# A change to a kernel

A Trainium2 kernel in raw Bass. Each change is traced through the code before it is run; then its result is given, and at the end why.

## The inputs

From the reference program:

~~~python
D_MODEL = 1024
BATCH = 1
SEQ = 256
DEPTH = 1
GRID_W = 64
CTX_LEN = 256
RMS_EPS = 1e-6
SHORT_CONV = 3
D_HYENA = 512
HYENA_ORDER = 2
HYENA_EMB_BANDS = 16
HYENA_EMB_DIM = 1 + 2 * HYENA_EMB_BANDS
HYENA_FILTER_HIDDEN = 64
HYENA_DECAY_TARGET = 1e-2
HYENA_MIN_DECAY = math.log(HYENA_DECAY_TARGET) / 1.5
HYENA_MAX_DECAY = math.log(HYENA_DECAY_TARGET) / 0.3
MLSTM_HEADS = 4
MLSTM_HEAD_DIM = 128
D_MLSTM = MLSTM_HEADS * MLSTM_HEAD_DIM
MLSTM_CHUNK = 128
N_BRANCHES = 2
HY_COLS = (HYENA_ORDER + 1) * D_HYENA
ML_COLS = 4 * D_MLSTM
GATE_COLS = 4 * MLSTM_HEADS
MERGE_COLS = N_BRANCHES * D_MODEL
ML_START = HY_COLS
GATE_START = ML_START + ML_COLS
MERGE_START = GATE_START + GATE_COLS
D_IN_PROJ = MERGE_START + MERGE_COLS
N_EXPERTS = 16
EC_CAPACITY_FACTOR = 2
D_FF_EXPERT = 2 * D_MODEL
DEPTH_2 = 2
HEAD_DIM = 64
NSA_HEADS = 8
NSA_KV_GROUPS = 2
NSA_HPG = NSA_HEADS // NSA_KV_GROUPS
MOBA_HEADS = 8
CMP_STRIDE = 16
CMP_LEN = 2 * CMP_STRIDE
CMP_HIDDEN = 128
def setup_inputs(seed=0):
    out = dict(first_inputs(seed))
    for name, value in second_inputs(seed + 1).items():
        if name != "x":
            out[name + "_2"] = value
    return out
def setup_inputs(seed=0):
    import zlib
    import numpy as np
    out = dict(_drawn_inputs(seed))
    spreads = {}
    factors = {'b_ada': 3.186,
     'norm_mix_g': 8.0,
     'norm_ffn_g': 7.249,
     'hy_f_b1': 8.0,
     'hy_f_w2': 2.831,
     'hy_f_b2': 7.142,
     'hy_f_w3': 2.928,
     'ml_norm_g': 42.67,
     'final_norm_g': 2.678,
     'norm_mix_2': 8.0,
     'norm_ffn_2': 6.531,
     'nsa_q_gain_2': 8.0,
     'nsa_k_gain_2': 8.0,
     'nsa_cmp_pe_2': 7.87,
     'moba_q_gain_2': 8.0,
     'moba_k_gain_2': 8.0}
    for name, (base, spread) in spreads.items():
        noise = np.random.default_rng([zlib.crc32(name.encode()), seed]).standard_normal(out[name].shape)
        drawn = base * np.exp(spread * noise) if base else spread * noise
        out[name] = __import__('jax').numpy.asarray(drawn.astype(out[name].dtype))
    for name, factor in factors.items():
        out[name] = (out[name] * factor).astype(out[name].dtype)
    return out
~~~

## The kernel

This version passes the check below. Parts that the changes do not touch are left out, as marked.

~~~python
from contextlib import ExitStack
import numpy as np
import concourse.bass as bass
from concourse import mybir
F32 = mybir.dt.float32
I32 = mybir.dt.int32
ALU = mybir.AluOpType
ACT = mybir.ActivationFunctionType
AX = mybir.AxisListType.X
P = 128
N = 256
NC = N // P
D = 1024
KD = D // P
EPS = 1e-6
# ... lines 16 to 18 left out
EXPERTS, CAP, FF1 = 16, 32, 2048
# ... lines 20 to 30 left out
        self.where, self.per, self.bank, self.loads, self.known = {}, {}, {}, {}, False
class Steps:
    def __init__(self, engine, k):
        self.engine, self.k, self.count, self.cur, self.now = engine, k, {}, None, None
    def stage(self, stage):
        self.cur = f"{stage}_{self.engine}"
        self.count.setdefault(self.cur, 0)
    def step(self, *names):
        self.count[self.cur] += 1
        self.now = (self.cur, self.count[self.cur])
        for n in names:
            self.k.book.where[n] = self.now
        return self.k.sem(self.cur), 1
    def last(self):
        return self.k.value(*self.now)
class Kernel:
    def __init__(self, nc, ctx, book):
        self.nc, self.ctx, self.book, self.sems, self.turn = nc, ctx, book, {}, None
# ... lines 49 to 58 left out
    def at(self, name, back=0):
        if not self.book.known:
            return self.value(*next(iter(self.book.where.values())), back)
        return self.value(*self.book.where[name], back)
    def value(self, sem, count, back=0):
        if not sem.startswith("expert_"):
            return self.sem(sem), count
        per = self.book.per.get(sem, 1)
# ... lines 67 to 69 left out
def view(t, off, parts, *dims):
    n = int(np.prod(dims))
    v = t[0:parts, off:off + n]
    if len(dims) == 2:
        return v.rearrange("p (a b) -> p a b", a=dims[0])
    if len(dims) == 3:
        return v.rearrange("p (a b c) -> p a b c", a=dims[0], b=dims[1])
    if len(dims) == 4:
        return v.rearrange("p (a b c d) -> p a b c d", a=dims[0], b=dims[1], c=dims[2])
    return v
def spread(ap, axis, n):
    u = ap.unsqueeze(axis)
    shape = list(u.shape)
    shape[axis] = n
    return u.broadcast_to(shape)
# ... lines 85 to 88 left out
def program(nc, ctx, A, out, book):
    K = Kernel(nc, ctx, book)
    at = K.at
    PE, AC, DV, SP = (Steps(n, K) for n in ("pe", "act", "dve", "sp"))
    def sb(name, n, parts=P):
        return ctx.enter_context(nc.sbuf_tensor(name, [parts, n], F32))
    ring = sb("ring", RING * TILE)
    xT = view(sb("xT", KD * N), 0, P, KD, N)
    hx = sb("hx", KD * 2 * N)
    scr = sb("scr", KD * 2 * N)
    mg = sb("mg", KD * 2 * N)
    arena = sb("arena", 24504)
    ident, ones = sb("ident", P), sb("ones", N)
# ... lines 102 to 104 left out
    banks = [ctx.enter_context(nc.psum_tensor(f"bank{i}", [P, 512], F32)) for i in range(8)]
# ... lines 106 to 111 left out
    c_mix, c_ffn, c_mln, c_fin, c_mix2, c_ffn2, c_bada = (C1[:, i:] for i in (0, 8, 16, 20, 28, 44, 60))
    adaX = [ada[:, 48 * i:48 * i + 48] for i in range(3)]
    adaC = ada[:, 144:160]
    gs = small[:, 0:8]
# ... lines 116 to 237 left out
    where = {key: i for i, (key, _) in enumerate(stream)}
# ... lines 239 to 257 left out
    turn = {"w": 0, "n": 6}
    def bank(pe, key):
        b = turn["w"] % turn["n"]
        turn["w"] += 1
        book.bank[key] = b
        return claim(pe, b, key)
    def bank_of(key):
        return banks[book.bank.get(key, 0)]
# ... lines 266 to 478 left out
    both = [(0, adaX[0]), (1, adaC)]
    adarow4 = arena[:, 23992:24504]
    LATER = ([("adaX0b", 16 + 16 * g, both[:1], c_bada) for g in range(2)]
# ... lines 482 to 484 left out
        stage = PE.cur
# ... lines 486 to 507 left out
        PE.cur = stage
# ... lines 509 to 539 left out
    def dve_later(v, g):
        name, first, outs, bias = LATER[g]
# ... lines 542 to 548 left out
        stage = PE.cur
# ... lines 550 to 559 left out
        PE.cur = stage
    def pe_late_turn(pe, g):
        stage = PE.cur
# ... lines 563 to 568 left out
        PE.cur = stage
# ... lines 570 to 590 left out
    def dve_stats_mean(v):
        DV.stage("stats")
        v.wait_ge(*at("stats"))
        v.tensor_scalar(st[:, 4:8], st[:, 0:4], 1.0 / D, EPS, ALU.mult, ALU.add).then_inc(*DV.step("stats mean"))
    def act_stats_root(act):
        AC.stage("stats")
        act.wait_ge(*at("stats mean"))
        act.activation(st[:, 4:8], st[:, 4:8], ACT.Sqrt).then_inc(*AC.step("stats root"))
    def dve_stats_scale(v):
        DV.stage("stats")
        v.wait_ge(*at("stats root"))
        v.reciprocal(st[:, 4:8], st[:, 4:8]).then_inc(*DV.step("stats scale"))
    def act_normed(act, key, src, i, read):
        AC.stage("stats")
        act.wait_ge(*at("stats scale"))
        act.wait_ge(*at(read))
        for c in range(NC):
            act.activation(src[:, c, :], src[:, c, :], ACT.Identity, scale=st[:, 4 + i + c:5 + i + c]).then_inc(
                *AC.step(f"{key} normed"))
    def act_modulate_c(act):
        AC.stage("norm")
        act.wait_ge(*at("gain c"))
        for k in range(KD):
            act.activation(hcx[:, k, 0:N], scrc[:, k, :], ACT.Identity, bias=adaC[:, k:k + 1],
                           scale=gsC[:, k:k + 1]).then_inc(*AC.step("hc done"))
    def dve_modulate_x(v):
        DV.stage("norm")
        v.wait_ge(*at("turnxn in3"))
        for k in range(KD):
            v.tensor_scalar(hcx[:, k, N:2 * N], scrx[:, k, :], gs[:, k:k + 1], adaX[0][:, k:k + 1], ALU.mult, ALU.add).then_inc(
                *DV.step("hx done"))
    def pe_turn_in(pe, key, src):
        PE.stage("turn")
        if key == "turnx":
            pe.wait_ge(*K.loaded("load_ident"))
            pe.wait_ge(*K.loaded("load_x"))
# ... lines 627 to 635 left out
    def act_turn_in(act, key, dst):
        AC.stage("turn")
        for kk in range(KD // 2):
            act.wait_ge(*at(f"full {key}{kk}"))
            b = bank_of(f"{key}{kk}")
            act.copy(dst[:, 2 * kk:2 * kk + 2, :], b[:, :].rearrange("p (a b) -> p a b", a=2)).then_inc(*AC.step(f"free {key}{kk}", f"{key} in{kk}"))
    def norm(key, src, n, dst, gain, shift, ready, given, sq, rs=None):
        rs = rs_ if rs is None else rs
        def pe_norm(pe):
            PE.stage("norm")
            pe.wait_ge(*at("ones"))
            b = bank(pe, key)
            for k in range(KD):
                pe.wait_ge(*at(f"{key} square{k}"))
                ins = pe.matmul(b[:, 0:n], ones[:, 0:P], sq[:, k, :], start=k == 0, stop=k == KD - 1)
            ins.then_inc(*PE.step(f"full {key}"))
        def act_squares(act):
            AC.stage("norm")
            for k in range(KD):
                act.wait_ge(*at(ready(k)))
                act.activation(sq[:, k, :], src[:, k, :], ACT.Square).then_inc(*AC.step(f"{key} square{k}"))
        def act_root(act):
            AC.stage("norm")
            act.wait_ge(*at(f"{key} mean"))
            act.activation(rs[:, 0:n], rs[:, 0:n], ACT.Sqrt).then_inc(*AC.step(f"{key} root"))
        def act_shift(act):
            AC.stage("norm")
            for k in range(KD):
                act.wait_ge(*at(f"{key} scaled{k}"))
                act.activation(dst[:, k, :], sq[:, k, :], ACT.Identity, bias=shift[:, k:k + 1]).then_inc(
# ... lines 666 to 671 left out
        def dve_mean(v):
# ... lines 673 to 675 left out
            v.tensor_scalar(rs[:, 0:n], b[:, 0:n], 1.0 / D, EPS, ALU.mult, ALU.add).then_inc(
                *DV.step(f"free {key}", f"{key} mean"))
        def dve_scale(v):
            DV.stage("norm")
            v.wait_ge(*at(f"{key} root"))
# ... lines 681 to 684 left out
            out_ = dst if shift is None else sq
            for k in range(KD):
                v.scalar_tensor_tensor(out_[:, k, :], src[:, k, :], gain[:, k:k + 1], rs[:, 0:n], ALU.mult,
                                       ALU.mult).then_inc(*DV.step(f"{key} scaled{k}"))
        def dve_norm(v):
            dve_mean(v)
            dve_scale(v)
# ... lines 692 to 747 stand in the diff
        for j in range(blocks):
            if j % per == 0:
                b = bank(pe, f"{key}{j // per}")
            o = (j % per) * n
            for k in range(KD):
                if fresh and j == 0:
                    pe.wait_ge(*at(f"{fresh} done{k}"))
                ins = pe.matmul(b[:, o:o + n], w[:, k, j * P:(j + 1) * P], h[:, k, :], start=k == 0, stop=k == KD - 1)
            if j % per == per - 1 or j == blocks - 1:
                ins.then_inc(*PE.step(f"full {key}{j // per}"))
        mark_used(pe, tkey)
    def pe_linear_tok(pe, key, tkey, h, fresh=None):
# ... lines 760 to 769 left out
    CONV = [("k", 0, c_bk, c_mlw[:, 4:], 8, N), ("k", 1, c_bk, c_mlw[:, 4:], 8, 64),
            ("q", 1, c_bq, c_mlw, 8, 64)] + [(f"hy{t}_", 1, c_bhy[:, 4 * t:], c_hyw[:, 4 * t:], 12, 64) for t in range(3)]
    wide_s = [view(scr, 1024 * i, P, 4, N) for i in range(4)]
# ... lines 773 to 777 left out
    def pe_seven_wide(pe, key):
# ... lines 779 to 781 left out
        def product(name, b, h, x, first=False):
            for j in range(2):
                o = b[:, j * 256:(j + 1) * 256]
                for k in range(4):
                    start = first and j == 0 and k == 0
                    if key == "k":
                        ins = pe.matmul(o, x[:, k, j * P:(j + 1) * P], h[:, k, :], start=start, stop=True, skip_group_check=True)
# ... lines 789 to 802 left out
        pe.wait_ge(*at(f"m1 copied {key}"))
# ... lines 804 to 913 left out
        stage = PE.cur
        PE.stage("project")
        pe_linear_T(pe, f"mergeA{t}_", f"merge1_{t}0", hcx[:, :, N:2 * N], N)
        PE.cur = stage
# ... lines 918 to 942 left out
    def act_conv(act, i):
        key, s, bias, _, _, _ = CONV[i]
# ... lines 945 to 994 left out
    def act_project(act):
# ... lines 996 to 1000 left out
        for key in "kv":
# ... lines 1002 to 1032 left out
        for i in range(2):
            act.wait_ge(*at(f"full o{i}"))
            b = bank_of(f"o{i}")
            for j in range(2):
                act.activation(sgo[:, 2 * i + j, :], b[:, j * N:(j + 1) * N], ACT.Sigmoid,
                                           bias=c_bo[:, 2 * i + j:2 * i + j + 1]).then_inc(*AC.step(f"free o{i}", "o ready"))
# ... lines 1039 to 1041 left out
    def act_merge_gates(act, t):
        stage = AC.cur
        AC.stage("project")
        for i in range(2):
            act.wait_ge(*at(f"full mergeA{t}_{i}"))
            b = bank_of(f"mergeA{t}_{i}")
            for j in range(2):
                blk = 4 * t + 2 * i + j
                act.activation(gates[:, blk % KD, blk // KD, :], b[:, j * N:(j + 1) * N], ACT.Sigmoid,
                               bias=c_bm[:, blk:blk + 1]).then_inc(*AC.step(f"free mergeA{t}_{i}", "gates0"))
        AC.cur = stage
# ... lines 1053 to 1095 left out
    def back(ap, d):
# ... lines 1097 to 1099 left out
        act.activation(r_t, r_t, ACT.Exp, scale=-1.0).then_inc(*AC.step("rows 2"))
# ... lines 1101 to 1218 left out
    def act_mlstm_head(act, h):
# ... lines 1220 to 1224 left out
        act.activation(U, U, ACT.Exp, scale=-1.0).then_inc(*AC.step(f"E{h}"))
        for d in range(2):
            act.activation(ai[:, d, :], b[:, d * N:(d + 1) * N], ACT.Exp, bias=m0c[:, h, d:d + 1],
                           scale=-1.0).then_inc(*AC.step(f"ai{h}", f"free Mb{h}"))
# ... lines 1229 to 1322 left out
    def act_hyena(act):
        AC.stage("hyena")
        act.wait_ge(*at("full S3"))
        for jj in range(2):
            act.wait_ge(*at(f"full yturn{jj}"))
            b = bank_of(f"yturn{jj}")
            act.copy(yaT[:, 2 * jj:2 * jj + 2, :], b[:, :].rearrange("p (j t) -> p j t", j=2)).then_inc(*AC.step(f"free yturn{jj}", "ya0"))
# ... lines 1330 to 1359 left out
    def mixer_out(p, wa, wb, wo, yb, ga, gate_ready):
# ... lines 1361 to 1376 left out
        def dve_out(v):
# ... lines 1378 to 1387 left out
            for t in range(2):
                for i in range(2):
# ... lines 1390 to 1392 left out
                    for j in range(2):
                        blk = 4 * t + 2 * i + j
                        v.scalar_tensor_tensor(xT[:, blk, :], b[:, j * N:(j + 1) * N], ga[:, 16 + blk:17 + blk],
                                                         xT[:, blk, :], ALU.mult, ALU.add).then_inc(*DV.step("free " + key, f"x mixed{p}", f"x mixed{p} {blk}"))
        return pe_out, dve_out
    def dve_gain(v, key, dst, gain, scale, *ready):
        v.wait_ge(*at("columns"))
        for step in ready:
            v.wait_ge(*at(step))
        v.scalar_tensor_tensor(dst, scale, 1.0, gain, ALU.add, ALU.mult).then_inc(*DV.step(key))
        v.wait_ge(*DV.last())
    e_wr = view(arena, 16384, P, KD, EXPERTS)
    e_iota, e_slot = arena[:, 16512:16544], arena[:, 16544:16545]
    e_aff = view(arena, 16548, P, NC, EXPERTS)
    e_pos = view(arena, 16580, P, NC, EXPERTS + 1)
    e_st = view(arena, 16614, P, 3, NC)
    e_top = arena[0:EXPERTS, 16620:16628]
    e_work = arena[0:EXPERTS, 16628:16884]
    e_sel = arena[0:EXPERTS, 16884:17140]
    e_row = arena[0:EXPERTS, 16628:17140]
    e_pa = arena[0:EXPERTS, 17140:17652]
    e_y = arena[:, 17652:18676]
    e_ps = view(arena, 18676, P, NC, CAP)
    e_xe = view(arena, 18740, P, KD, CAP)
    e_gx = arena[:, 18996:19252]
    e_t = arena[:, 19252:19508]
    e_G = arena[:, 19508:19764]
    e_h = arena[:, 19764:20276]
# ... lines 1421 to 1426 stand in the diff
    ring_of = {t: N_PRE + m for m, t in enumerate((5, 6, 7, 8, 10, 11))}
    def act_moe_loads(act):
        act.wait_ge(*at("full yturn1"))
        act.wait_ge(*at("ya0"))
        for dst, src in ((e_wr, A["w_router"][0].rearrange("(k p) n -> p k n", p=P)), (e_iota, A["k_iota"]),
                         (e_slot, A["k_slot"])):
            act.dma_start(dst, src).then_inc(*K.load("load_moe"))
    def pe_route(pe):
        PE.stage("route")
        turn["n"] = 4
        pe_late(pe, -2)
        pe.wait_ge(*K.loaded("load_moe"))
        b = bank(pe, "logits")
        for k in range(KD):
            pe.wait_ge(*at(f"h ffn0 done{k}"))
            ins = pe.matmul(b[0:EXPERTS, 0:N], e_wr[:, k, :], h2[:, k, :], start=k == 0, stop=k == KD - 1)
        ins.then_inc(*PE.step("full logits"))
        def tokens(c, i):
            b = bank(pe, f"htok{c}{i}")
            for j in range(4):
                ins = pe.transpose(b[:, j * P:(j + 1) * P], h2[:, 4 * i + j, c * P:(c + 1) * P], ident[:, :])
# ... lines 1448 to 1451 left out
        for c in range(NC):
            ins = pe.transpose(b[:, c * 16:(c + 1) * 16], e_work[:, c * P:(c + 1) * P], ident[0:16, 0:16])
# ... lines 1454 to 1459 left out
        for c in range(NC):
            ins = pe.transpose(b[0:EXPERTS, c * P:(c + 1) * P], e_aff[:, c, :], ident[:, :])
        ins.then_inc(*PE.step("full affT"))
        pe.wait_ge(*at("y zero"))
        for b in range(4, 8):
            key = f"moe{b}"
            pe.matmul(claim(pe, b, key)[:, :], e_y[:, 0:P], e_y[:, 0:512], start=True, stop=True,
                                   skip_group_check=True).then_inc(*PE.step("full " + key))
# ... lines 1468 to 1477 left out
        pe.wait_ge(*at("first slots"))
        claim(pe, 2, "expert bank2")
        pe_gather(pe, "first ")
        pe.wait_ge(*at("first rows"))
# ... lines 1482 to 1484 left out
    def pe_gather(pe, name):
# ... lines 1486 to 1489 left out
        ins.then_inc(*PE.step(f"{name}gathered"))
# ... lines 1491 to 1494 left out
    def act_route(act):
        act_late(act, -2)
        AC.stage("route")
        act.activation(e_warm[:, 0:1], ones[0:1, 0:1], ACT.Exp).then_inc(*AC.step())
# ... lines 1499 to 1504 left out
        for c in range(NC):
            for i in range(2):
                act.wait_ge(*at(f"full htok{c}{i}"))
                b = bank_of(f"htok{c}{i}")
                act.copy(e_htok[:, c, 512 * i:512 * i + 512], b[:, :]).then_inc(*AC.step(f"free htok{c}{i}", "h tokens"))
        act_late(act, -1)
        AC.stage("route")
        act.wait_ge(*at("first gathered"))
        act.copy(e_gx, banks[2][:, 0:256]).then_inc(*AC.step("first rows"))
    def dve_route(v):
        DV.stage("route")
        v.memset(e_y, 0.0).then_inc(*DV.step("y zero"))
# ... lines 1517 to 1519 left out
        v.tensor_copy(e_work, b[0:EXPERTS, 0:N]).then_inc(*DV.step("free logits", "logit rows"))
# ... lines 1521 to 1527 left out
        v.tensor_tensor(e_aff, e_aff, spread(e_st[:, 2, :], 2, EXPERTS), ALU.mult).then_inc(*DV.step("affinity"))
        v.wait_ge(*at("full affT"))
        b = bank_of("affT")
        v.tensor_copy(e_work, b[0:EXPERTS, 0:N]).then_inc(*DV.step())
# ... lines 1532 to 1543 left out
        v.tensor_scalar(e_pa[:, 0:N], e_work, 1.0, None, ALU.subtract).then_inc(*DV.step("slots"))
        v.tensor_copy(e_pa[:, N:2 * N], bank_of("affT")[0:EXPERTS, 0:N]).then_inc(*DV.step("free affT"))
        v.wait_ge(*K.loaded("load_moe"))
        v.wait_ge(*at("full postok"))
        b = bank_of("postok")
        v.tensor_copy(e_pos[:, :, 0:EXPERTS], b[:, 0:32].rearrange("p (c e) -> p c e", c=NC)).then_inc(*DV.step("free postok"))
        v.wait_ge(*DV.last())
        v.tensor_tensor(e_ps, spread(e_iota, 1, NC), e_pos[:, :, 0:1].broadcast_to([P, NC, CAP]), ALU.is_equal).then_inc(
            *DV.step("first slots"))
        dve_late(v, -2)
        dve_late(v, -1)
        DV.stage("route")
        v.wait_ge(*at("first turned"))
# ... lines 1557 to 1578 stand in the diff
                    return extra_of[t].rearrange("p (a b) -> p a b", a=a)
                if first:
                    n = ring_of[t]
                    pe.wait_ge(tile_sem(n), 16 * (n // RING + 1))
                else:
                    n = EXP0 + t
                    pe.wait_ge(tile_sem(n), i * (16 * N_EXP // RING) + 16 * (n // RING + 1))
                return place(n, P, a, b)
            pe.wait_ge(*at("xe", back=1))
            pe.wait_ge(*at("y copied", back=1))
            for s in range(2):
                for t in range(4):
                    w = tile(4 * s + t, 2, 4 * 512)
                    for kk in range(2):
                        for j in range(4):
                            ins = pe.matmul(banks[s][32 * j:32 * j + 32, :], e_xe[:, 2 * t + kk, :],
# ... lines 1595 to 1614 stand in the diff
            pe.wait_ge(*at("G"))
            for j in range(KD):
                ins = pe.matmul(banks[4 + j // 2][:, (j % 2) * N:(j % 2 + 1) * N], e_y[:, j * P:(j + 1) * P], e_G,
                                    start=False, stop=True, skip_group_check=True)
# ... lines 1619 to 1628 stand in the diff
            act.wait_ge(*at("h ready", back=1))
            act.activation(e_h, banks[0][:, :], ACT.Silu).then_inc(*AC.step("silu"))
            act.wait_ge(*at("hT full"))
            act.copy(e_hT.rearrange("p a b -> p (a b)"), banks[2][:, :]).then_inc(*AC.step("hT copied"))
            act.wait_ge(*at("y full"))
            act.wait_ge(*at("scattered", back=1))
            act.copy(e_y[:, 0:512], banks[0][:, :]).then_inc(*AC.step())
# ... lines 1636 to 1642 stand in the diff
            v.tensor_tensor(e_ps, spread(e_iota, 1, NC), e_pos[:, :, bass.ds(i + 1, 1)].broadcast_to([P, NC, CAP]),
                            ALU.is_equal).then_inc(*DV.step("ps"))
            v.tensor_scalar(e_row, e_pa, ident[0:EXPERTS, bass.ds(i, 1)], None, ALU.mult).then_inc(*DV.step("row"))
            v.wait_ge(*at("row full"))
            v.wait_ge(*at("scattered", back=1))
            v.tensor_copy(e_t, banks[3][:, N:2 * N]).then_inc(*DV.step())
            v.wait_ge(*DV.last())
            v.scalar_tensor_tensor(e_G, banks[3][:, 0:N], e_slot, e_t, ALU.is_equal, ALU.mult).then_inc(*DV.step("G"))
            v.wait_ge(*at("silu"))
            v.wait_ge(*at("b full"))
            v.tensor_tensor(e_h, e_h, banks[1][:, :], ALU.mult).then_inc(*DV.step("h ready"))
# ... lines 1654 to 1663 stand in the diff
    tabA = view(arena, 5680, P, NC, 4, HD)
    tabB = view(arena, 6192, P, NC, 4, HD)
    cs = view(arena, 23700, P, NC, 2, 32)
    qT = view(arena, 7088, P, 8, N)
    kT = view(arena, 9136, P, 8, N)
    sC = view(arena, 11184, P, 2, 2, 4, 32)
# ... lines 1670 to 1702 left out
    sm = view(scr, 0, P, 3, 2, 384)
    pt = view(scr, 2304, P, 2, 2, 384)
# ... lines 1705 to 1707 left out
    def sp_second_loads(sp):
        sp.wait_ge(*at("full S3"))
        def load(dst, src, **kw):
            sp.dma_start(dst, src, **kw).then_inc(*K.load("load_second"))
# ... lines 1712 to 1724 left out
    def pe_rope(pe):
        PE.stage("rope")
        pe.wait_ge(*K.loaded("load_second"))
        b = bank(pe, "pet")
        for l in range(LAYERS):
            ins = pe.transpose(b[0:HD, l * 32:(l + 1) * 32], peraw[:, l, :], ident[0:32, 0:32])
        ins.then_inc(*PE.step("full pet"))
    def dve_turn_pe(v):
        DV.stage("rope")
        v.wait_ge(*at("full pet"))
        v.tensor_copy(pet, bank_of("pet")[0:HD, 0:64]).then_inc(*DV.step("free pet", "pe ready"))
# ... lines 1736 to 1741 left out
    def dve_rope(v):
        DV.stage("rope")
        v.wait_ge(*K.loaded("load_second"))
        v.tensor_tensor(fold, ident[:, 0:32], ident[:, 32:64], ALU.add).then_inc(*DV.step())
        for i in (64, 96):
            v.wait_ge(*DV.last())
            v.tensor_tensor(fold, fold, ident[:, i:i + 32], ALU.add).then_inc(*DV.step())
# ... lines 1749 to 1759 left out
        for i in range(2):
# ... lines 1761 to 1764 left out
            book.where[f"angle{i}"] = DV.now
        v.wait_ge(*at("sine1"))
    def pe_in(pe, l):
        PE.stage("second")
        for t in range(6):
            if t in SEVEN:
# ... lines 1771 to 1776 stand in the diff
    m1, u2, u3 = scr[:, 2048:2304], scr[:, 2304:2560], scr[:, 2560:2816]
    def quarter(w, kh, nh):
        return w[:, 4 * kh:4 * kh + 4, 256 * nh:256 * nh + 256]
    def part(th, kh):
        return h2[:, 4 * kh:4 * kh + 4, th * P:(th + 1) * P]
    def tsums(half):
        return [tsum[:, half, i].rearrange("p (k n) -> p k n", k=4) for i in range(4)]
    def pe_seven(pe, key, tkey, half, s_ready, between=None):
        w = tile(pe, tkey)
        T1, T2, T3, T4 = tsums(half)
        S1, S2, S3, S4 = (ssum[:, i] for i in range(4))
        def product(name, b, a, x, first):
            for k in range(4):
                ins = pe.matmul(b[:, 0:256], a[:, k, :], x[:, k, :], start=first and k == 0, stop=True, skip_group_check=True)
# ... lines 1791 to 1803 left out
        pe.wait_ge(*at(f"m1 copied {key}"))
# ... lines 1805 to 1811 left out
    def dve_tsum(v, key, tkey, half, two_back, i):
        w = tile(v, tkey)
        T1, T2, T3, T4 = tsums(half)
# ... lines 1815 to 1826 left out
    def dve_ssum(v, ready, name):
        v.wait_ge(*at(ready))
# ... lines 1829 to 1836 left out
    def dve_seven(v, key, tkey, half, after, before, out, gate=None):
# ... lines 1838 to 1843 left out
        v.wait_ge(*at(f"m1 copied {key}"))
# ... lines 1845 to 1870 left out
    def dve_in_tiles(v, l):
        DV.stage("second")
        todo = [(f"in{l}_{t}", f"in{l}_{t}", n % 2, f"in{l}_{SEVEN[n - 2]}" if n >= 2 else None) for n, t in enumerate(SEVEN)]
        for i in range(4):
            dve_tsum(v, *todo[0], i)
        dve_ssum(v, f"h mix{l + 1} done", f"S in{l}")
        for n, t in enumerate(SEVEN):
            lo = IN_COLS[t][0]
# ... lines 1879 to 1884 stand in the diff
        act.wait_ge(*at("x moe" if l == 0 else "ffn read0"))
        for t, (lo, hi) in enumerate(IN_COLS):
            if t in SEVEN:
                key = f"in{l}_{t}"
                b = bank_of(f"{key}r1")[:, 0:256]
                act.wait_ge(*at(f"m1 {key}"))
                if t != SEVEN[0]:
                    act.wait_ge(*at(f"c21 in{l}_{SEVEN[SEVEN.index(t) - 1]}"))
                act.copy(m1, b).then_inc(*AC.step(f"m1 copied {key}"))
                act.wait_ge(*at(f"m2 {key}"))
                act.copy(qkv[:, 0, lo:lo + 256], b).then_inc(*AC.step(f"free {key}r1", f"in{l} {t}"))
                continue
            for c in range(NC):
                key = f"in{l}_{t}{c}"
# ... lines 1899 to 1904 stand in the diff
            for col, H, lo, _ in GROUPS:
                act.activation(sqh[:, c, lo * HD:(lo + H) * HD], qkv[:, c, col:col + H * HD], ACT.Square).then_inc(*AC.step(f"squares{l}"))
        for c in range(NC):
            act.activation(qkv[:, c, KV0 + 768:KV0 + 792], qkv[:, c, KV0 + 768:KV0 + 792], ACT.Sigmoid).then_inc(*AC.step(f"head gates{l}"))
        act.wait_ge(*at(f"head mean{l}"))
        act.activation(msq, msq, ACT.Sqrt).then_inc(*AC.step(f"head root{l}"))
    def dve_in(v, l):
        DV.stage("second")
        v.wait_ge(*at("sine1"))
        g4 = gain_l[:, l].rearrange("p g (s e) -> p g s e", s=2)
        for c in range(NC):
            a4 = tabA[:, c].rearrange("p g (s e) -> p (g s) e", s=2)
            b4 = tabB[:, c].rearrange("p g (s e) -> p g s e", s=2)
            v.tensor_tensor(a4, gain_l[:, l].rearrange("p g (s e) -> p (g s) e", s=2),
                                      spread(cs[:, c, 0, :], 1, 8), ALU.mult).then_inc(*DV.step())
            v.scalar_tensor_tensor(b4[:, :, 0, :], g4[:, :, 1, :], -1.0, spread(cs[:, c, 1, :], 1, 4),
                                             ALU.mult, ALU.mult).then_inc(*DV.step())
            v.tensor_tensor(b4[:, :, 1, :], g4[:, :, 0, :], spread(cs[:, c, 1, :], 1, 4), ALU.mult).then_inc(*DV.step())
        v.wait_ge(*at(f"squares{l}"))
        v.tensor_reduce(msq, sqh.rearrange("p c (h e) -> p c h e", e=HD), AX, ALU.add).then_inc(*DV.step())
        v.wait_ge(*DV.last())
        v.tensor_scalar(msq, msq, 1.0 / HD, EPS, ALU.mult, ALU.add).then_inc(*DV.step(f"head mean{l}"))
        v.wait_ge(*at(f"head root{l}"))
        v.reciprocal(msq, msq).then_inc(*DV.step())
        v.wait_ge(*DV.last())
        for c in range(NC):
            for col, H, lo, g in GROUPS:
                x = qkv[:, c, col:col + H * HD].rearrange("p (h e) -> p h e", e=HD)
                v.tensor_tensor(x, x, spread(msq[:, c, lo:lo + H], 2, HD), ALU.mult).then_inc(*DV.step())
        v.wait_ge(*DV.last())
        for c in range(NC):
            for col, H, lo, g in GROUPS:
                x = qkv[:, c, col:col + H * HD].rearrange("p (h e) -> p h e", e=HD)
                t = sqh[:, c, lo * HD:(lo + H) * HD].rearrange("p (h e) -> p h e", e=HD)
                v.tensor_tensor(t[:, :, 0:32], x[:, :, 32:64], spread(tabB[:, c, g, 0:32], 1, H), ALU.mult).then_inc(*DV.step())
                v.tensor_tensor(t[:, :, 32:64], x[:, :, 0:32], spread(tabB[:, c, g, 32:64], 1, H), ALU.mult).then_inc(*DV.step())
        v.wait_ge(*DV.last())
        for c in range(NC):
            for col, H, lo, g in GROUPS:
                x = qkv[:, c, col:col + H * HD].rearrange("p (h e) -> p h e", e=HD)
                v.tensor_tensor(x, x, spread(tabA[:, c, g, :], 1, H), ALU.mult).then_inc(*DV.step())
# ... lines 1946 to 1950 left out
    def pe_compress(pe, l):
# ... lines 1952 to 1954 left out
        pe.wait_ge(*at("pe ready"))
# ... lines 1956 to 1966 left out
        for s in range(2):
# ... lines 1968 to 1970 left out
            for q in range(4):
                for cg in range(4):
                    jj = 4 * q + cg
                    half = jj // 8
# ... lines 1975 to 1991 left out
        ins = pe_cvalues(pe, l, bank(pe, f"cval{l}"))
# ... lines 1993 to 2011 left out
        key = f"gt2{l}20"
# ... lines 2013 to 2120 left out
        book.bank[key] = 6 + pair % 2
        return book.bank[key]
    def pe_attend(pe, l):
# ... lines 2124 to 2145 left out
        def values(m):
# ... lines 2147 to 2153 left out
            for c in range(NC):
                for par in range(2):
                    o = b[64 * par:64 * par + 64, c * P:N]
                    p_ = pt[:, m % 2, par, 0:N] if c == 0 else pt[:, m % 2, par, N:N + P]
                    ins = pe.matmul(o, qkv[:, c, vcol[par]:vcol[par] + HD], p_, start=c == 0 and br != 1, stop=True,
                                    skip_group_check=True)
# ... lines 2160 to 2335 left out
        key = f"gt2{l}{t}{i}"
# ... lines 2337 to 2345 left out
        key = f"gt2{l}{t}{i}"
# ... lines 2347 to 2582 left out
        key = f"res{c}{i}"
# ... lines 2584 to 2673 left out
    def _(v):
        DV.stage("tables")
        v.memset(ones[:, :], 1.0).then_inc(*DV.step("ones"))
# ... lines 2677 to 2683 left out
        dve_gain(v, "gain c", gsC, c_mix[:, 0:8], adaC[:, 8:16], "adaX0a")
        dve_gain(v, "gain mix0", gs, c_mix[:, 0:8], adaX[0][:, 8:16], "adaX0a")
# ... lines 2686 to 2688 left out
        dve_mlstm(v)
        dve_rope(v)
        m_out[0][1](v)
        dve_turn_pe(v)
        dve_gain(v, "gain ffn0", gs, c_ffn[:, 0:8], adaX[0][:, 32:40], "adaX0b")
        n_ffn0[2](v)
# ... lines 2695 to 2701 stand in the diff
                v.memset(sC, 0.0).then_inc(*DV.step())
            dve_in_tiles(v, l)
            dve_blocks(v, l)
            dve_late(v, 3 * l)
            dve_in(v, l)
            dve_dup(v, l)
# ... lines 2708 to 2712 left out
            dve_gain(v, f"gain ffn{l + 1}", gs, c_ffn2[:, 8 * l:8 * l + 8], adaX[l + 1][:, 32:40], ("ada20", "ada21 part4")[l])
# ... lines 2714 to 2716 left out
    def _(sp):
        SP.stage("sync")
        def one(n, item):
            _, (src, parts, a, b) = item
            if n >= RING:
                old = n - RING
                if N_PRE <= old < POST0:
                    sp.wait_ge(*at(f"expert used{(old - EXP0) % N_EXP}"))
# ... lines 2725 to 2740 left out
        def extra_tile(t):
            sp.dma_start(extra_of[t], expert_src(0, t)).then_inc(K.sem(f"tile_extra{t}"), 16)
# ... lines 2743 to 2762 left out
        K.turn = 0
        for t, old in ((10, 5), (11, 6)):
            sp.wait_ge(*at(f"expert used{old}"))
            expert_tile(ring_of[t], 0, t)
        for t, old in enumerate((7, 8, 10, 11)):
            sp.wait_ge(*at(f"expert used{old}"))
            expert_tile(EXP0 + N_EXP + t, 1, t)
        with sp.Fori(1, EXPERTS - 1) as i:
            K.turn = i
            for t in range(RING, N_EXP):
                sp.wait_ge(*at(f"expert used{t - RING}"))
                expert_tile(EXP0 + t, i, t)
            for t in range(RING):
                sp.wait_ge(*at(f"expert used{N_EXP - RING + t}"))
                expert_tile(EXP0 + t, i + 1, t)
        K.turn = None
        for t in range(RING, N_EXP):
            sp.wait_ge(*at(f"expert used{t - RING}"))
# ... lines 2781 to 2783 left out
        for c, i in RESULT:
            sp.wait_ge(*at(f"result{c}{i}"))
            sp.dma_start(out[0, c * P:(c + 1) * P, 512 * i:512 * i + 512],
                         otok[:, c, 512 * i:512 * i + 512]).then_inc(*K.load("stored"))
        sp.wait_ge(*K.loaded("stored"))
    book.loads = K.loads
# ... lines 2790 to 2833 left out
def kernel(**inputs):
# ... lines 2835 to 2838 left out
    book = Book()
    for turn in range(2):
# ... lines 2841 to 2845 left out
        book.known = True
    r = run_bass_kernel_spmd(nc, [arrays], core_ids=[0])
    return r.results[0]["out_0"]
~~~

## The check

Each version is built for the chip and then run in the instruction-level simulator with its race detector on. The run must end, and the outputs must be finite and agree with the reference within bounds. A version can fail by a data race, a semaphore race, a deadlock, NaN or inf, wrong values, a read of memory that it has not written, or a refusal by the build. The simulator fills memory that was never written with NaN and refuses most reads of bytes that still belong to an earlier tile.

## Change 1, to the kernel above

~~~diff
--- before.py
+++ after.py
@@ -692,56 +692,64 @@
         return pe_norm, act_norm, dve_norm, act_squares, act_root, act_shift, dve_mean, dve_scale
     rs_ = sb("rs", N)
     sqx, sqg = view(scr, 0, P, KD, N), view(scr, 2048, P, KD, N)
-    rs_fin = scr[:, 0:N]
+    rs_fin = scr[:, 1024:1024 + N]
     g_join = cols[:, 308:316]
     def pe_join(pe):
         PE.stage("join")
-        pe.wait_ge(*at("ones"))
-        for key, sq in (("join g", sqg), ("join x", sqx)):
-            b = bank(pe, key)
-            for k in range(KD):
-                pe.wait_ge(*at(f"{key} square{k}"))
-                ins = pe.matmul(b[:, 0:N], ones[:, 0:P], sq[:, k, :], start=k == 0, stop=k == KD - 1)
-            ins.then_inc(*PE.step(f"full {key}"))
+        pe.wait_ge(*at("join weights"))
+        b = bank(pe, "join g")
+        for k in range(KD):
+            pe.wait_ge(*at(f"join square{k}"))
+            ins = pe.matmul(b[:, 0:N], w_join[:, k, :], sqx[:, k, :], start=k == 0, stop=k == KD - 1)
+        ins.then_inc(*PE.step("full join g"))
+    def pe_fin(pe):
+        PE.stage("join")
+        pe.wait_ge(*at("fin squares"))
+        b = bank(pe, "join x")
+        for k in range(2):
+            ins = pe.matmul(b[:, 0:N], ones[:, 0:P], sqx[:, k, :], start=k == 0, stop=k == 1)
+        ins.then_inc(*PE.step("full join x"))
+        PE.stage("second")
     def act_join(act):
         AC.stage("join")
         for k in range(KD):
             act.wait_ge(*at(f"x moe {k}"))
-            act.activation(sqg[:, k, :], xT[:, k, :], ACT.Square, scale=c_fin[:, k:k + 1]).then_inc(*AC.step(f"join g square{k}"))
-        act.wait_ge(*at("join mean"))
-        act.activation(rs_[:, 0:N], rs_[:, 0:N], ACT.Sqrt).then_inc(*AC.step("join root"))
+            act.activation(sqx[:, k, :], xT[:, k, :], ACT.Square).then_inc(*AC.step(f"join square{k}"))
+        act.wait_ge(*at("join eps"))
+        act.wait_ge(*at("full join g"))
+        act.activation(rs_[:, 0:N], bank_of("join g")[:, 0:N], ACT.Sqrt, bias=e_eps[:, 1:2]).then_inc(
+            *AC.step("free join g", "join root"))
         for k in range(KD):
             act.wait_ge(*at(f"join scaled{k}"))
             act.activation(h2[:, k, :], sqg[:, k, :], ACT.Identity, bias=adaX[1][:, k:k + 1]).then_inc(
                 *AC.step(f"h mix1 done{k}", "h mix1 done"))
-        act.wait_ge(*at("fin mean"))
-        act.activation(rs_fin, rs_fin, ACT.Sqrt).then_inc(*AC.step("fin root"))
+    def act_fin(act):
+        AC.stage("join")
+        act.wait_ge(*at("full join x"))
+        act.activation(rs_fin, bank_of("join x")[:, 0:N], ACT.Sqrt, bias=e_eps[:, 0:1], scale=1.0 / D).then_inc(
+            *AC.step("free join x", "fin root"))
+        AC.stage("second")
     def dve_join(v):
         DV.stage("join")
-        v.wait_ge(*at("x moe"))
-        for k in range(KD):
-            v.tensor_tensor(sqx[:, k, :], xT[:, k, :], xT[:, k, :], ALU.mult).then_inc(*DV.step(f"join x square{k}"))
-        v.tensor_tensor(g_join, gs, c_fin[:, 0:8], ALU.mult).then_inc(*DV.step())
-        v.wait_ge(*at("full join x"))
         v.wait_ge(*at("full join g"))
-        bx, bg = bank_of("join x"), bank_of("join g")
-        v.tensor_scalar(rs_[:, 0:N], bx[:, 0:N], EPS / D, EPS * EPS, ALU.mult, ALU.add).then_inc(*DV.step())
-        v.wait_ge(*DV.last())
-        v.scalar_tensor_tensor(rs_[:, 0:N], bg[:, 0:N], 1.0 / D, rs_[:, 0:N], ALU.mult, ALU.add).then_inc(
-            *DV.step("free join g", "join mean"))
-        v.tensor_scalar(rs_fin, bx[:, 0:N], 1.0 / D, EPS, ALU.mult, ALU.add).then_inc(*DV.step("free join x", "fin mean"))
+        v.tensor_tensor(sqx[:, 0:4, :], sqx[:, 0:4, :], sqx[:, 4:8, :], ALU.add).then_inc(*DV.step("join halves"))
         v.wait_ge(*at("join root"))
         v.reciprocal(rs_[:, 0:N], rs_[:, 0:N]).then_inc(*DV.step())
         v.wait_ge(*DV.last())
         for k in range(KD):
             v.scalar_tensor_tensor(sqg[:, k, :], xT[:, k, :], g_join[:, k:k + 1], rs_[:, 0:N], ALU.mult, ALU.mult).then_inc(
                 *DV.step(f"join scaled{k}"))
+        v.wait_ge(*at("join halves"))
+        v.tensor_tensor(sqx[:, 0:2, :], sqx[:, 0:2, :], sqx[:, 2:4, :], ALU.add).then_inc(*DV.step("fin squares"))
+    def dve_fin(v):
+        DV.stage("join")
         v.wait_ge(*at("fin root"))
         v.reciprocal(rs_fin, rs_fin).then_inc(*DV.step())
         v.wait_ge(*DV.last())
         for k in range(KD):
             v.scalar_tensor_tensor(xT[:, k, :], xT[:, k, :], c_fin[:, k:k + 1], rs_fin, ALU.mult, ALU.mult).then_inc(
                 *DV.step("x final"))
+        DV.stage("second")
     def pe_linear_T(pe, key, tkey, h, n, blocks=4, fresh=None):
         w = tile(pe, tkey)
         per = 512 // n
@@ -1421,6 +1429,8 @@
     e_hT = view(arena, 20276, P, 4, P)
     e_warm = arena[0:1, 20900:20902]
     e_htok = view(hx, KD * N, P, NC, D)
+    e_eps = arena[:, 20902:20904]
+    a_join, w_join = arena[:, 20904:20912], view(hx, KD * N, P, KD, P)
     EXTRA = [(0, view(arena, 0, P, TILE)), (1, view(arena, 4096, P, TILE)), (2, view(arena, 8192, P, TILE)),
              (3, view(arena, 12288, P, TILE)), (4, mg[:, :]), (9, scr[:, :])]
     extra_of = dict(EXTRA)
@@ -1557,22 +1567,25 @@
         v.tensor_copy(e_xe.rearrange("p (j k) s -> p k j s", k=2),
                       banks[2][:, 256:512].rearrange("p (k j s) -> p k j s", k=2, j=4)).then_inc(*DV.step("first xe"))
     oner16 = ones[0:16, :]
-    def loop(eng, Q, body):
+    def loop(eng, Q, body, last):
         Q.stage("expert")
         eng.sem_inc(K.sem(Q.cur), book.per.get(Q.cur, 1))
         K.turn = 0
         body(0)
         Q.count[Q.cur] = 0
-        with eng.Fori(1, EXPERTS) as i:
+        with eng.Fori(1, EXPERTS - 1) as i:
             K.turn = i
             body(i)
+        book.per[Q.cur] = Q.count[Q.cur]
+        Q.count[Q.cur] = 0
+        K.turn = EXPERTS - 1
+        last()
         K.turn = None
-        book.per[Q.cur] = Q.count[Q.cur]
     def pe_experts(pe):
         PE.stage("route")
         pe.wait_ge(*at("first xe"))
-        def body(i):
-            first = isinstance(i, int)
+        def body(i, last=False):
+            first = isinstance(i, int) and not last
             def tile(t, a, b):
                 if first and t in extra_of:
                     pe.wait_ge(K.sem(f"tile_extra{t}"), 16)
@@ -1595,20 +1608,33 @@
                                                 w[:, kk, 512 * j:512 * j + 512], start=t + kk == 0, stop=t + kk == 4)
                     ins.then_inc(*PE.step(f"expert used{4 * s + t}", *([("a full", "b full")[s]] if t == 3 else [])))
             pe.wait_ge(*at("G", back=1))
-            pe.wait_ge(*at("row"))
+            pe.wait_ge(*at("last row" if last else "row"))
             pe.matmul(banks[3][:, :], ones[0:EXPERTS, 0:P], e_row, start=True, stop=True).then_inc(*PE.step("row full"))
-            pe.wait_ge(*at("h ready"))
+            pe.wait_ge(*at("last h ready" if last else "h ready"))
             for k in range(4):
                 ins = pe.transpose(banks[2][:, k * P:(k + 1) * P], e_h[:, k::4], ident[:, :])
             ins.then_inc(*PE.step("hT full"))
-            pe.wait_ge(*at("hT copied"))
+            pe.wait_ge(*at("last hT copied" if last else "hT copied"))
             for t in range(4):
                 w = tile(8 + t, 4, D)
                 for half in range(2):
                     for k in range(4):
                         ins = pe.matmul(banks[half][32 * k:32 * k + 32, :], e_hT[:, k, 32 * t:32 * t + 32],
                                             w[:, k, 512 * half:512 * half + 512], start=t == 0, stop=t == 3)
+                    if last and t == 3 and half == 0:
+                        PE.stage("last")
+                        ins.then_inc(*PE.step("last y0 full"))
+                        PE.stage("expert")
                 ins.then_inc(*PE.step(f"expert used{8 + t}", *(["y full"] if t == 3 else [])))
+            if last:
+                PE.stage("last")
+                pe.wait_ge(*at("last G"))
+                for j in range(KD):
+                    pe.wait_ge(*at(f"last y{j // 4}"))
+                    ins = pe.matmul(banks[4 + j // 2][:, (j % 2) * N:(j % 2 + 1) * N], e_y[:, j * P:(j + 1) * P], e_G,
+                                        start=False, stop=True, skip_group_check=True)
+                    ins.then_inc(*PE.step(f"last scattered{j}"))
+                return
             pe.wait_ge(*at("ps"))
             pe_gather(pe, "")
             pe.wait_ge(*at("y copied"))
@@ -1619,10 +1645,10 @@
             ins.then_inc(*PE.step("scattered"))
             pe.wait_ge(*at("rows"))
             pe_gather_turn(pe, "")
-        loop(pe, PE, body)
+        loop(pe, PE, body, lambda: body(EXPERTS - 1, True))
         turn["n"] = 6
         for b in range(4):
-            book.where[f"free expert bank{b}"] = book.where.get(("y copied", "y copied", "xe", "G")[b], (PE.cur, 1))
+            book.where[f"free expert bank{b}"] = book.where.get(("last y0", "last y1", "last hT copied", "last G")[b], (PE.cur, 1))
     def act_experts(act):
         def body(i):
             act.wait_ge(*at("a full"))
@@ -1636,7 +1662,18 @@
             act.copy(e_y[:, 512:1024], banks[1][:, :]).then_inc(*AC.step("y copied"))
             act.wait_ge(*at("gathered"))
             act.copy(e_gx, banks[2][:, 0:256]).then_inc(*AC.step("rows"))
-        loop(act, AC, body)
+        def last():
+            AC.stage("last")
+            act.wait_ge(*at("a full"))
+            act.wait_ge(*at("h ready", back=1))
+            act.activation(e_h, banks[0][:, :], ACT.Silu).then_inc(*AC.step("last silu"))
+            act.wait_ge(*at("hT full"))
+            act.copy(e_hT.rearrange("p a b -> p (a b)"), banks[2][:, :]).then_inc(*AC.step("last hT copied"))
+            act.activation(e_warm[:, 0:1], ones[0:1, 0:1], ACT.Sqrt).then_inc(*AC.step())
+            act.wait_ge(*at("scattered", back=1))
+            act.wait_ge(*at("last y0 full"))
+            act.copy(e_y[:, 0:512], banks[0][:, :]).then_inc(*AC.step("last y0"))
+        loop(act, AC, body, last)
     def dve_experts(v):
         def body(i):
             v.wait_ge(*at("gathered", back=1))
@@ -1654,10 +1691,33 @@
             v.wait_ge(*at("turned"))
             v.tensor_copy(e_xe.rearrange("p (j k) s -> p k j s", k=2),
                           banks[2][:, 256:512].rearrange("p (k j s) -> p k j s", k=2, j=4)).then_inc(*DV.step("xe"))
-        loop(v, DV, body)
+        def last():
+            DV.stage("last")
+            v.wait_ge(*at("gathered", back=1))
+            v.tensor_scalar(e_row, e_pa, ident[0:EXPERTS, EXPERTS - 1:EXPERTS], None, ALU.mult).then_inc(*DV.step("last row"))
+            v.tensor_tensor(a_join, c_fin[:, 0:8], c_fin[:, 0:8], ALU.mult).then_inc(*DV.step())
+            v.memset(e_eps[:, 0:1], EPS).then_inc(*DV.step())
+            v.memset(e_eps[:, 1:2], EPS * EPS).then_inc(*DV.step("join eps"))
+            v.wait_ge(*DV.last())
+            v.tensor_scalar(a_join, a_join, EPS, 1.0 / D, ALU.add, ALU.mult).then_inc(*DV.step())
+            v.wait_ge(*DV.last())
+            v.tensor_copy(w_join, spread(a_join, 2, P)).then_inc(*DV.step("join weights"))
+            v.wait_ge(*at("row full"))
+            v.wait_ge(*at("scattered", back=1))
+            v.tensor_copy(e_t, banks[3][:, N:2 * N]).then_inc(*DV.step())
+            v.wait_ge(*DV.last())
+            v.scalar_tensor_tensor(e_G, banks[3][:, 0:N], e_slot, e_t, ALU.is_equal, ALU.mult).then_inc(*DV.step("last G"))
+            v.wait_ge(*at("last silu"))
+            v.wait_ge(*at("b full"))
+            v.tensor_tensor(e_h, e_h, banks[1][:, :], ALU.mult).then_inc(*DV.step("last h ready"))
+            dve_gain(v, "gain mix1", gs, c_mix2[:, 0:8], adaX[1][:, 8:16], "ada20")
+            v.tensor_tensor(g_join, gs, c_fin[:, 0:8], ALU.mult).then_inc(*DV.step())
+            v.wait_ge(*at("y full"))
+            v.tensor_copy(e_y[:, 512:1024], banks[1][:, :]).then_inc(*DV.step("last y1"))
+        loop(v, DV, body, last)
         DV.stage("moeout")
-        v.wait_ge(*at("scattered"))
         for j in range(KD):
+            v.wait_ge(*at(f"last scattered{j}"))
             v.scalar_tensor_tensor(xT[:, j, :], banks[4 + j // 2][:, (j % 2) * N:(j % 2 + 1) * N],
                                              adaX[0][:, 40 + j:41 + j], xT[:, j, :], ALU.mult, ALU.add).then_inc(*DV.step(f"free moe{4 + j // 2}", "x moe", f"x moe {j}"))
     qkv = view(arena, 0, P, NC, MERGE2)
@@ -1771,6 +1831,8 @@
                 pe_seven(pe, f"in{l}_{t}", f"in{l}_{t}", SEVEN.index(t) % 2, f"S in{l}")
             else:
                 pe_linear_tok(pe, f"in{l}_{t}", f"in{l}_{t}", h2, None if t else f"h mix{l + 1}")
+                if l == 0 and t == 0:
+                    pe_fin(pe)
     SEVEN = (1, 3, 4, 5)
     tsum = view(arena, 7088, P, 2, 4, 1024)
     ssum = view(arena, 15280, P, 4, 4, P)
@@ -1879,6 +1941,8 @@
             after = (lambda i, n=n: dve_tsum(v, *todo[n + 1], i)) if n < 3 else None
             dve_seven(v, *todo[n][:3], after, todo[n - 1][0] if n else None,
                       lambda c, h: qkv[:, c, lo + 256 * h:lo + 256 * h + 256])
+            if l == 0 and n == 0:
+                dve_fin(v)
     IN_COLS = [(0, 512), (512, 1024), (1024, 1304), (1304, 1816), (1816, 2328), (2328, 2840)]
     def act_in(act, l):
         AC.stage("second")
@@ -1899,6 +1963,8 @@
                 act.wait_ge(*at("full " + key))
                 b = bank_of(key)
                 act.copy(qkv[:, c, lo:hi], b[:, 0:hi - lo]).then_inc(*AC.step("free " + key, f"in{l} {t}"))
+            if l == 0 and t == 0:
+                act_fin(act)
         act.wait_ge(*AC.last())
         act.wait_ge(*at(f"in{l}_5 sums"))
         for c in range(NC):
@@ -2695,7 +2761,8 @@
         dve_route(v)
         dve_experts(v)
         for l in range(LAYERS):
-            dve_gain(v, f"gain mix{l + 1}", gs, c_mix2[:, 8 * l:8 * l + 8], adaX[l + 1][:, 8:16], ("ada20", "ada21 part1")[l])
+            if l:
+                dve_gain(v, "gain mix2", gs, c_mix2[:, 8:16], adaX[2][:, 8:16], "ada21 part1")
             n_mix[l][2](v)
             if l == 0:
                 v.memset(kct, 0.0).then_inc(*DV.step())
~~~

### Trace

1. Hunks in order.
- Join: `rs_fin` moves to `scr[:, 1024:1280]`. One weighted sum into bank "join g" replaces two sums. `pe_fin`, `act_fin` and `dve_fin` are split out, with bank "join x".
- Names: `e_eps` is arena 20902:20904, `a_join` is arena 20904:20912, and `w_join` is hx 2048:3072.
- `loop`: Fori covers 1..14, then `last()` runs with `K.turn` 15. New semaphores are last_pe, last_act and last_dve.
- PE body: gets a `last` branch with "last y0 full" and eight "last scattered{j}" steps on banks 4 to 7. The free map for banks 0 to 3 changes.
- ACT and DVE: own `last()` bodies. The moeout loop waits per j.
- Second stage: the fin functions are called after tile t=0 (PE, ACT) and after n=0 (DVE). The "gain mix1" step moves into DVE's `last`.

2. Join algebra. The old root argument was sum(x²c²)/D + EPS·sum(x²)/D + EPS². The new weight is (c²+EPS)·(1/D), and the bias `e_eps[:, 1:2]` is EPS². These are equal. `spread(a_join, 2, P)` has shape [128, 8, 128], which matches `w_join`. As stationary operand, every output partition gets the same weighted sum. For fin, blocks 0..3 += 4..7, then 0..1 += 2..3, and ones sums k=0,1. All eight blocks are counted once, and scale 1/D with bias EPS matches the old formula.

3. Are these bytes free? `w_join` lies on `e_htok`, which the gathers read. DVE's last begins with `v.wait_ge(*at("gathered", back=1))`, which is turn 14, and that turn gathers for expert 15. The last PE branch returns before any gather, so no later reader exists. `e_eps` and `a_join` start just past `e_warm` (20900:20902). Printed second-stage views end at 17328 (ssum) or start at 23700 (cs). The views in lines 1670 to 1702 are left out, so nothing is claimed about them.

4. `rs_fin` lies on sqx block 4. Its last reader is "join halves". ACT writes it after "full join x", which follows "fin squares", which follows "join halves". "join halves" overwrites blocks 0..3 only after "full join g", when PE has read them. m1, u2 and u3 start at 2048, clear of it.

5. Semaphore counts in the last turn. `book.per` is stored before the count is reset, so PE's turn 15 recounts used0..7, row full, hT full, used8..11/y full in the same order as the loop. "last y0 full" is stepped on last_pe, then `PE.stage("expert")` restores the name, so expert_pe is not shifted. ACT and DVE leave their expert semaphores at turn 14, and the printed waits of turn 15 on them all carry back=1 ("xe", "y copied", "G", "h ready"). Waits for new values use "last ..." names. The bank map was changed to last names too.

6. Does the last turn cycle?
- PE needs last row, last h ready and last hT copied.
- DVE gives last row at once. Its e_G needs row full, and its e_h product needs last silu and b full.
- ACT's silu needs a full; its hT copy needs hT full.
- DVE's gain waits "ada20" before "last y1". The old code waited for it right after the expert loop, with only moeout between on DVE, and `dve_late` calls stand in `dve_route`. The line that steps "ada20" is left out.

No cycle shows in the printed lines.

7. Second-stage order. PE does in0_0, then `pe_fin` (waits "fin squares" from `dve_join`), then `pe_seven`. ACT does the t=0 copies, then `act_fin`, then m1. DVE does dve_seven n=0, then `dve_fin`. Each waits only on earlier work. `act_fin` frees "join x".

8. Operands. ACT reads PSUM with [P,1] SBUF bias, which is legal. `e_h * banks[1]` has one PSUM input. Memsets and copies are fp32. g_join is written after `dve_gain` has waited on its own step. a_join is read after the step of "join eps", a later step of the same semaphore, so it is covered.

9. e_y in the last turn. ACT fills columns 0:512 after "last y0 full" and scattered 14. At that moment PE is on half=1, bank 1, while ACT reads bank 0, which is a different bank. DVE copies bank 1 after "y full" into 512:1024, having waited scattered 14 earlier. PE waits `last y{j // 4}` before each j.

10. Scatter against moeout. PE writes `banks[4 + j // 2][:, (j % 2) * N:(j % 2 + 1) * N]` and steps "last scattered{j}" after each j. DVE waits only "last scattered{j}" and then reads the same slice.
- j=0: DVE may read bank 4 columns 0:256 once "last scattered0" is reached. PE next issues j=1 into bank 4 columns 256:512, and its only wait is "last y0", already met.
- Middle, j=4: DVE reads bank 6 columns 0:256 while j=5 writes bank 6 columns 256:512.
- j=6: bank 7 in the same way.
- Odd j is harmless, since PE has left that bank.

Does any line order DVE's even read against PE's odd write? The removed line was `v.wait_ge(*at("scattered"))`, which put all eight matmuls before the first read. The replacement gives no such edge.

11. Is a half-bank split enough? The bytes are disjoint, but the Trainium skill's PSUM page says TensorE writing and VectorE reading one bank × quadrant collide even at disjoint columns, and must be guarded by bank. All 128 partitions are used by both, so the quadrants coincide. Elsewhere in the printed code `pe_linear_T` increments only at the end of a bank.

12. Timing. DVE's own "last y1" copy delays its j=0 read, so j=1 may already be over. For j=4, PE needs "last y1", and DVE has four prior reads to do. The real overlap is thus possible rather than certain, but nothing orders the pair. A checker that looks only at bytes would not report it.

13. Weighing. Algebra, buffers, counts and wait order close in the printed lines. The one open item is DVE reading half of banks 4 to 7 with PE free to write the other half, a PSUM bank conflict. It would be met in moeout, before any output is compared. The forecast is a data race of the bank kind, with a clean pass as the alternative if only overlapping bytes or actual simultaneity count.

Verdict before the run: it fails with a data race (chance of passing: 42 in 100).

### Result

The version failed with a data race.

~~~text
PsumBankConflict: PSUM bank conflict (core 0): DVE READ(bank4) and the earlier PE WRITE(bank4) both use PSUM bank 4, partitions 0-31, and nothing orders them: the earlier instruction is PE instruction #3352 and engine DVE is only synchronized with PE instructions through #3351.
Prior Instruction I-2256 :  PE Matmult wait:S[last_act]>=4 out=[dt.float32@bank4_set+256:[[512, 128], [1, 256]]] in=[dt.float32@arena_set+19508:[[24504, 128], [1, 256]], dt.float32@arena_set+17780:[[24504, 128], [1, 128]]] start_tensor_calc=False stop_tensor_calc=True tile_size=(128, 128) tile_position=(0, 0)  update:S[last_pe]++1
Current Instruction I-8366 : DVE TensorScalarPtr wait:S[last_pe]>=2 out=[dt.float32@xT_set:[[2048, 128], [1, 256]]] in=[dt.float32@bank4_set:[[512, 128], [1, 256]], dt.float32@ada_set+40:[[160, 128], [1, 1]], dt.float32@xT_set:[[2048, 128], [1, 256]]] op0=AluOpType.mult reverse0=False op1=AluOpType.add reverse1=False apply_transpose=False is_tensor_scalar_addr=False is_scalar_tensor_tensor=True is_tensor_tensor_scan=False negate_second_output=False  update:S[moeout_dve]++1
~~~

## Trying a fix

Step 10 found it: the prior instruction, on bank4_set+256, is scatter j=1; DVE reads bank 4 after last_pe>=2, the count of "last scattered0". The repair makes each pair of moeout reads wait for the bank's odd scatter; PE keeps its per-j release of `e_y` halves.

~~~diff
--- before.py
+++ after.py
@@ -1718,5 +1718,5 @@
         DV.stage("moeout")
         for j in range(KD):
-            v.wait_ge(*at(f"last scattered{j}"))
+            v.wait_ge(*at(f"last scattered{j | 1}"))
             v.scalar_tensor_tensor(xT[:, j, :], banks[4 + j // 2][:, (j % 2) * N:(j % 2 + 1) * N],
                                              adaX[0][:, 40 + j:41 + j], xT[:, j, :], ALU.mult, ALU.add).then_inc(*DV.step(f"free moe{4 + j // 2}", "x moe", f"x moe {j}"))
~~~

For j=0, 2, 4 and 6 the wait now covers the second and last scatter into that bank, so both reads of banks 4 to 7 follow every PE write there. No cycle arises: PE needs only "last y0" and "last y1", both made before moeout begins. Counts on last_pe stay unchanged. The remaining risk lies behind this point: `e_eps` may overlap a left-out arena view before `act_fin` reads it. A pass is more likely than not. Chance of passing: 77 in 100.

The patched version passed the check.

The run confirms the bank order; the patched version was not run on a chip. The patch cures the fault: reads of banks 4 to 7 follow both writes, giving up overlap inside a bank and keeping it between banks. The forecast's "PE needs only" is false: the scatter also waits on "last G", and ACT makes "last y0", unordered with moeout's start. Its `e_eps` worry, about left-out views, did not show as a failure.

## Why change 1 failed

The deciding rule, on the Trainium skill's PSUM page, is that two engines on one bank × quadrant must be ordered, even at disjoint columns. Before the change, `v.wait_ge(*at("scattered"))` put all eight scatter matmuls before the first moeout read. The per-j wait put both writes to a bank before the read for odd j alone.

A chip would be exposed too: the skill says a real overlap raises `PSUM_COLLISION` and can return wrong data.

The trace in hindsight. The forecast was right. Steps 10 and 11 hold and decided it: one names the unordered pair, the other supplies the rule. The first result settles the doubt in steps 12 and 13: the checker asks for an order on the bank, not for shared bytes or actual simultaneity. The patched version keeps the join algebra, `w_join`, `rs_fin`, `e_eps` and the last-turn counts, and the check found no fault in them. Step 6 ("ada20") and step 3 (the unseen views) touched left-out lines, and both said so.

To carry over. When one wait for a group of matmuls is split into a wait per matmul, check that every write by another engine to the PSUM bank and quadrants being read is ordered before or after the read, not only the writes to the columns read; a step per half bank can leave the sibling write unordered.
